# A change to a kernel

A Trainium2 kernel in Tile. Each change is traced through the code before it is run; then its result is given, and at the end why.

## The inputs

From the reference program:

~~~python
D_MODEL = 2048
BATCH = 1
SEQ = 512
DEPTH = 1
CONV_WIDTH = D_MODEL // 2
CONV_KERNEL = 31
POOL_WIDTH = D_MODEL // 2
POOL_WINDOWS = (2, 4, 8, 16)
N_POOL_GROUPS = len(POOL_WINDOWS)
POOL_GROUP = POOL_WIDTH // N_POOL_GROUPS
POOL_OUT_GROUP = D_MODEL // N_POOL_GROUPS
MAX_WINDOW = max(POOL_WINDOWS)
N_BRANCHES = 2
IN_COLS = 2 * CONV_WIDTH + POOL_WIDTH + N_BRANCHES * D_MODEL
FFN_HIDDEN = int(math.ceil(8 * D_MODEL / 3 / 256)) * 256
DEEPNORM_ALPHA = (2.0 * DEPTH) ** 0.25
DEEPNORM_BETA = (8.0 * DEPTH) ** -0.25
LN_EPS = 1e-5
kernel_name = "hybrid_conv_pool_gated_deepnorm"
_first_inputs = setup_inputs
_narrow_inputs = setup_inputs
_drawn_inputs = setup_inputs
def setup_inputs(seed: int = 0) -> dict:
    key = jax.random.key(seed)
    ks = jax.random.split(key, 17)
    L, D = DEPTH, D_MODEL
    f32 = jnp.float32
    nrm = lambda k, shape, s: jax.random.normal(k, shape, f32) * s
    return {
        "x": jax.random.normal(ks[0], (BATCH, SEQ, D), f32),
        "w_in": nrm(ks[1], (L, D, IN_COLS), D ** -0.5),
        "dw_kernel": nrm(ks[2], (L, CONV_KERNEL, CONV_WIDTH), CONV_KERNEL ** -0.5),
        "dw_bias": nrm(ks[3], (L, CONV_WIDTH), 0.02),
        "conv_ln_g": 1.0 + nrm(ks[4], (L, CONV_WIDTH), 0.02),
        "conv_ln_b": nrm(ks[5], (L, CONV_WIDTH), 0.02),
        "w_conv_out": nrm(ks[6], (L, CONV_WIDTH, D), CONV_WIDTH ** -0.5),
        "w_pool": nrm(ks[7], (L, N_POOL_GROUPS, POOL_GROUP, POOL_OUT_GROUP), POOL_GROUP ** -0.5),
        "pool_scale": 1.0 + nrm(ks[8], (L, D), 0.02),
        "w_out": nrm(ks[9], (L, D, D), D ** -0.5 * DEEPNORM_BETA),
        "ln1_g": 1.0 + nrm(ks[10], (L, D), 0.02),
        "ln1_b": nrm(ks[11], (L, D), 0.02),
        "w_ffn_in": nrm(ks[12], (L, D, 2 * FFN_HIDDEN), D ** -0.5),
        "w_ffn_out": nrm(ks[13], (L, FFN_HIDDEN, D), FFN_HIDDEN ** -0.5 * DEEPNORM_BETA),
        "ln2_g": 1.0 + nrm(ks[14], (L, D), 0.02),
        "ln2_b": nrm(ks[15], (L, D), 0.02),
    }
def setup_inputs(seed=0):
    import zlib
    import numpy as np
    out = dict(_first_inputs(seed))
    spreads = {}
    factors = {'dw_bias': 8.0,
     'conv_ln_g': 8.0,
     'conv_ln_b': 8.0,
     'pool_scale': 8.0,
     'ln1_g': 2.75,
     'ln1_b': 2.788,
     'ln2_g': 2.782,
     'ln2_b': 2.75}
    for name, (base, spread) in spreads.items():
        noise = np.random.default_rng([zlib.crc32(name.encode()), seed]).standard_normal(out[name].shape)
        drawn = base * np.exp(spread * noise) if base else spread * noise
        out[name] = __import__('jax').numpy.asarray(drawn.astype(out[name].dtype))
    for name, factor in factors.items():
        out[name] = (out[name] * factor).astype(out[name].dtype)
    return out
def setup_inputs(seed=0):
    out = dict(_narrow_inputs(seed))
    wider = {'conv_ln_g': 4.59, 'conv_ln_b': 4.26, 'pool_scale': 3.69, 'ln2_g': 3.12, 'ln2_b': 3.13}
    for name, times in wider.items():
        mean = out[name].mean()
        out[name] = (mean + times * (out[name] - mean)).astype(out[name].dtype)
    return out
def setup_inputs(seed=0):
    import zlib
    import numpy as np
    out = dict(_drawn_inputs(seed))
    spreads = {}
    factors = {}
    for name, (base, spread) in spreads.items():
        noise = np.random.default_rng([zlib.crc32(name.encode()), seed]).standard_normal(out[name].shape)
        drawn = base * np.exp(spread * noise) if base else spread * noise
        out[name] = __import__('jax').numpy.asarray(drawn.astype(out[name].dtype))
    for name, factor in factors.items():
        out[name] = (out[name] * factor).astype(out[name].dtype)
    return out
~~~

## The kernel

This version passes the check below. Parts that the changes do not touch are left out, as marked.

~~~python
from contextlib import ExitStack
import numpy as np
import concourse.bass as bass
import concourse.tile as tile
from concourse import mybir
from concourse._compat import with_exitstack
from concourse.masks import make_identity
F32 = mybir.dt.float32
F32R = mybir.dt.float32r
I32 = mybir.dt.int32
AF = mybir.ActivationFunctionType
ALU = mybir.AluOpType
PSUM = bass.MemoryType.PSUM
DRAM = bass.MemoryType.DRAM
P = 128
D = 2048
S = 512
H = S // 2
CW = 1024
TAPS = 31
HID = 5632
WINDOWS = (2, 4, 8, 16)
ALPHA = 2.0 ** 0.25
EPS = 1e-5
KT = D // P
# ... lines 26 to 33 stand in the diff
C_DWB = C_DW + 8 * TAPS
C_CG = C_DWB + 8
C_CB = C_CG + 8
C_PS = C_CB + 8
C_G1 = C_PS + 16
C_B1 = C_G1 + 16
# ... lines 40 to 49 stand in the diff
    pp = ctx.enter_context(tc.tile_pool(name="ps", bufs=8, space=PSUM))
    def pair(dt=F32, shape=(2, 512)):
# ... lines 52 to 57 stand in the diff
    make_identity(nc, ident)
    pr = const.tile([P, C_END], F32, name="pr")
    def col(c):
        return pr[:, c:c + 1]
    def f32(t):
        return t.bitcast(F32)
# ... lines 64 to 74 stand in the diff
    def stretch(ap, *lead):
        at = len(blocks)
        blocks.extend(ap[lead + (g,)] for g in range(ap.shape[len(lead)]))
        return at
    use = {}
    for g in range(4):
        use["glu", g] = stretch(w1, g)
    for g in range(PLAIN):
        use["gate", g] = stretch(w1, 4 + g)
    strassen = []
    strassen_order = [8, 9] + list(range(PLAIN, 8))
    for i, g in enumerate(strassen_order):
        use["gate", g] = stretch(wgs, i)
    strassen.append(range(use["gate", strassen_order[0]], len(blocks)))
    for g in range(4):
        use["yc", g] = stretch(wconv, g)
        use["yp", g] = stretch(wpool, g)
    for c in range(2):
        use["out", c] = stretch(wout, c)
# ... lines 94 to 105 stand in the diff
            use["fo", r, c] = len(blocks)
            blocks.extend(wfo[c, g] for g in range(g0, g0 + n))
        g0 += n
    def in_strassen(n):
        return any(n in r for r in strassen)
# ... lines 111 to 175 stand in the diff
    def spread(items, n):
        return [items[i * len(items) // n:(i + 1) * len(items) // n] for i in range(n)]
    def channel_major(at, n_blocks, hi, lo, ps=None, half=None, during=()):
        ps = ps or [bank() for _ in range(4)]
        sl = slice(0, 512) if half is None else slice(H * half, H * half + H)
        during = spread(during, n_blocks)
        for g in range(n_blocks):
            for f in during[g]:
                f()
            wh, wl = weights(at + g)
            for k in range(2):
                kt = 2 * g + k
                for c in range(4):
                    cs = slice(c * P, (c + 1) * P)
                    first = g == 0 and k == 0
                    last = g == n_blocks - 1 and k == 1
                    o = ps[c][:, sl]
                    nc.tensor.matmul(o, lhsT=wh[:, k, cs], rhs=hi[kt], start=first, stop=False)
                    nc.tensor.matmul(o, lhsT=wh[:, k, cs], rhs=lo[kt], start=False, stop=False)
                    nc.tensor.matmul(o, lhsT=wl[:, k, cs], rhs=hi[kt], start=False, stop=last)
        return ps
    def position_major(at, n_blocks, hi, lo, tbs, during=()):
        ps = {t: bank() for t in tbs}
        during = spread(during, n_blocks)
        for g in range(n_blocks):
            for f in during[g]:
                f()
            wh, wl = weights(at + g)
            for k in range(2):
                kt = 2 * g + k
                for t in tbs:
                    ts = slice(t * P, (t + 1) * P)
                    first = g == 0 and k == 0
                    last = g == n_blocks - 1 and k == 1
                    nc.tensor.matmul(ps[t], lhsT=hi[kt][:, ts], rhs=wh[:, k, :], start=first, stop=False)
                    nc.tensor.matmul(ps[t], lhsT=hi[kt][:, ts], rhs=wl[:, k, :], start=False, stop=False)
                    nc.tensor.matmul(ps[t], lhsT=lo[kt][:, ts], rhs=wh[:, k, :], start=False, stop=last)
        return ps
    def mean_rstd(stats):
        mv = small.tile([P, 2], F32, name="mv")
        nc.vector.bn_aggr(mv, stats)
        v = small.tile([P, 1], F32, name="v")
        nc.vector.tensor_scalar(v, mv[:, 1:2], EPS, None, op0=ALU.add)
        i = small.tile([P, 1], I32, name="i")
        nc.vector.tensor_scalar(i, v.bitcast(I32), 1, None, op0=ALU.logical_shift_right)
        vs = small.tile([P, 3], F32, name="vs")
        for k, f in enumerate((64.0, 16.0, 4.0)):
            nc.vector.tensor_scalar(vs[:, k:k + 1], v, f, None, op0=ALU.mult)
        y = small.tile([P, 1], F32, name="y")
        nc.vector.tensor_scalar(y.bitcast(I32), i, -1.0, float(0x5F3759DF - (3 << 23) - (1 << 31)),
                                op0=ALU.mult, op1=ALU.add)
        for k in range(3):
            t = small.tile([P, 1], F32, name="t")
            nc.vector.scalar_tensor_tensor(t, y, vs[:, k:k + 1], y, op0=ALU.mult, op1=ALU.mult)
            y2 = small.tile([P, 1], F32, name="y")
            nc.vector.scalar_tensor_tensor(y2, t, -3.0, y, op0=ALU.add, op1=ALU.mult)
# ... lines 232 to 234 left out
    def load_x(g):
        t = pair()
        for k in (0, 1) if g == 0 else (slice(0, 2),):
            nc.scalar.dma_start(t[:, k], xT[:, 2 * g:2 * g + 2][:, k])
        x_raw.append(t)
    def split_x(g):
        if g == 5:
            nc.scalar.dma_start(pr, prm)
        while len(x_raw) < min(KT // 2, g + 3):
            load_x(len(x_raw))
        h, l = pair(F32R), pair(F32R)
        for k in (0, 1) if g == 0 else (slice(0, 2),):
            if g == 0:
                nc.vector.tensor_copy(h[:, k], x_raw[g][:, k])
            else:
                nc.scalar.copy(h[:, k], x_raw[g][:, k])
            nc.vector.tensor_tensor(l[:, k], x_raw[g][:, k], f32(h[:, k]), op=ALU.subtract)
        xh.extend(halves([h]))
        xl.extend(halves([l]))
    def conv_taps(u, c):
# ... lines 255 to 257 left out
        def tap(s):
            nc.vector.scalar_tensor_tensor(acc[:, s:], u[:, :S - s], col(C_DW + c * TAPS + TAPS - 1 - s),
                                           acc[:, s:], op0=ALU.mult, op1=ALU.add)
        background.append(first)
        for s in range(1, TAPS):
            background.append(lambda s=s: tap(s))
# ... lines 264 to 270 left out
    for g in range(4):
        ps = channel_major(use["glu", g], 8, xh, xl, during=[lambda i=i: split_x(i) for i in range(8)] if g == 0 else ())
        u, acc = pair(), pair()
        for i in range(2):
            sg = unit()
            nc.scalar.activation(sg, ps[2 + i], AF.Sigmoid)
            nc.vector.tensor_tensor(u[:, i], ps[i], sg, op=ALU.mult)
            conv_taps((u[:, i], acc[:, i]), 2 * g + i)
        conv.extend(halves([acc]))
    gates = [[dram.tile([P, 2, 512], F32, name=f"gate{g}_{i}") for i in range(2)] for g in range(10)]
    acts = [dram.tile([P, 2, 512], F32, name=f"conv{i}") for i in range(4)]
    def take(t):
        r = pair()
# ... lines 284 to 286 left out
    def pool_pair(i):
# ... lines 288 to 292 left out
        def double():
            s, q, u = state
            n = pair()
            nc.vector.tensor_tensor(n[:, :, q:], s[:, :, q:], s[:, :, :S - q], op=ALU.add)
            nc.vector.tensor_copy(n[:, :, :q], s[:, :, :q])
            state[:] = n, 2 * q, u
        def finish():
            s, _, u = state
            for k in range(2):
                nc.vector.tensor_tensor(s[:, k, :w - 1], s[:, k, :w - 1],
                                        pr[:, C_RC + 16 * i:C_RC + 16 * i + w - 1], op=ALU.mult)
            nc.vector.scalar_tensor_tensor(s, s, 1.0 / w, u, op0=ALU.mult, op1=ALU.subtract)
            pooled[i] = [halves([t]) for t in split(s)]
        return [start] + [double] * (w.bit_length() - 1) + [finish]
    normed = {}
    def norm_conv(t):
        ts = slice(t * P, (t + 1) * P)
        b2 = [bank(), bank()]
        st = small.tile([P, 2, 6], F32, name="cst")
        for h in range(2):
            for c in range(4):
                nc.tensor.transpose(b2[h][:, c * P:(c + 1) * P], conv[4 * h + c][:, ts], ident)
            nc.vector.bn_stats(st[:, h, :], b2[h])
        mu, rs = mean_rstd(st)
        nm = small.tile([P, 1], F32, name="nm")
        nc.vector.scalar_tensor_tensor(nm, mu, -1.0, rs, op0=ALU.mult, op1=ALU.mult)
        for h in range(2):
            if t % 2 == 0:
                normed[t // 2, h] = pair()
            nc.scalar.activation(normed[t // 2, h][:, t % 2], b2[h], AF.Identity, bias=nm, scale=rs)
    def swish(c):
        s = pair()
        for i in range(2):
            b = bank()
            ks = slice((2 * c + i) % 4 * P, (2 * c + i) % 4 * P + P)
            for t in range(TB):
                nc.tensor.transpose(b[:, t * P:(t + 1) * P], normed[t // 2, c // 2][:, t % 2, ks], ident)
            nc.scalar.activation(s[:, i], b, AF.Silu, bias=col(C_CB + 2 * c + i), scale=col(C_CG + 2 * c + i))
        nc.gpsimd.dma_start(acts[c], s)
    sums_x, raw_x = {}, {}
    def load_sum_x(i):
        if i not in raw_x:
            raw_x[i] = pair(), pair()
            for j, r in zip((i, i + 4), raw_x[i]):
                nc.scalar.dma_start(r, xT[:, 2 * j:2 * j + 2])
    def sum_x(i):
        load_sum_x(i)
        r1, r2 = raw_x.pop(i)
        a11, a21, a12, a22 = (r[:, :, H * h:H * h + H] for r in (r1, r2) for h in range(2))
        for o, a, b, op in ((a22, a21, a22, ALU.add), (a21, a11, a21, ALU.subtract),
                            (a11, a22, a11, ALU.subtract), (a12, a12, a11, ALU.subtract)):
            nc.vector.tensor_tensor(o, a, b, op=op)
        sums_x[i] = split(r1), split(r2)
    def operand_x(n, g, j):
        if n in (1, 2, 4):
            kt, at = 2 * g + j + (0 if n == 1 else 8), (H if n == 4 else 0)
            return (t[kt][:, at:at + H] for t in (xh, xl))
        r, at = {6: (0, 0), 7: (0, H), 3: (1, 0), 5: (1, H)}[n]
        return (t[:, j, at:at + H] for t in sums_x[g][r])
    def products(ns, w, g, ps, operand):
        for n in ns:
            wh, wl = w[n]
            for j in range(2):
                h, l = operand(n, g, j)
                for p in range(2):
                    cs = slice(p * P, (p + 1) * P)
                    o = ps[n][:, p * H:(p + 1) * H]
                    first, last = g == 0 and j == 0 and p == 0, g == 3 and j == 1 and p == 1
# ... lines 361 to 368 stand in the diff
        lambda: (norm_conv(2), norm_conv(3), load_sum_x(0)),
        lambda: (swish(0), swish(1), load_sum_x(1)), lambda: (swish(2), swish(3), sum_x(0)),
        lambda: (load_sum_x(2), sum_x(1)), lambda: (load_sum_x(3), sum_x(2)), lambda: sum_x(3), lambda: None]
    for g in range(PLAIN):
        pg = channel_major(use["gate", g], 8, xh, xl, during=during[g])
        for i in range(2):
            m = pair()
            for k in range(2):
                nc.scalar.activation(m[:, k], pg[2 * i + k], AF.Sigmoid)
            nc.gpsimd.dma_start(gates[g][i], m)
    taken = {}
    def strassen_gates(s, during=()):
        ns = (1, 2, 6, 7, 3, 5, 4)
        ps = {n: bank() for n in ns}
        during = spread(during, 4)
        for g in range(4):
            for f in during[g]:
                f()
            products(ns, weights(use["gate", s] + g), g, ps, operand_x)
        a, b, c11, c12 = (unit() for _ in range(4))
        nc.scalar.copy(a, ps[1])
        add(c11, ps[2], a)
        add(a, ps[6], a)
        add(b, ps[7], a)
        add(c12, ps[3], a)
        add(c12, ps[5], c12)
        add(a, ps[5], b)
        add(b, ps[4], b)
        for t, i, h in ((c11, 0, 0), (c12, 1, 0), (a, 1, 1), (b, 0, 1)):
            if s < 8:
                nc.scalar.activation(t, t, AF.Sigmoid)
            nc.gpsimd.dma_start(gates[s][i][:, :, h * H:h * H + H], t.rearrange("p (k s) -> p k s", k=2))
    def take_gate(g):
        taken["gate", g] = [take(gates[g][i]) for i in range(2)]
    ah, al = [], []
    def take_act_conv(c):
        taken["conv", c] = take(acts[c])
    def split_act_conv(c):
        h, l = split(taken["conv", c])
        ah.extend(halves([h]))
        al.extend(halves([l]))
    last = (lambda: None, lambda: take_act_conv(0), lambda: (split_act_conv(0), take_act_conv(1)),
            lambda: (split_act_conv(1), take_act_conv(2)))
    for s in strassen_order:
        strassen_gates(s, last if s == strassen_order[-1] else ())
    mh, ml = [], []
    for g in range(4):
        during = [lambda: take_gate(g), lambda: None, lambda: take_gate(4 + g), lambda: None]
        if g == 0:
            during[:2] = lambda: (split_act_conv(2), take_act_conv(3)), lambda: (split_act_conv(3), take_gate(g))
        pools = spread(pool_pair(g), 3) + [[]]
        during = [lambda d=d, fs=fs: [f() for f in [d] + fs] for d, fs in zip(during, pools)]
        pc = channel_major(use["yc", g], 4, ah, al, during=during)
        for c, m in enumerate(halves(taken["gate", g])):
            nc.vector.tensor_tensor(m, pc[c], m, op=ALU.mult)
        py = channel_major(use["yp", g], 1, *pooled[g])
        for c, m in enumerate(halves(taken["gate", 4 + g])):
            nc.vector.scalar_tensor_tensor(m, py[c], col(C_PS + 4 * g + c), m, op0=ALU.mult, op1=ALU.mult)
        for m, mc in zip(taken["gate", 4 + g], taken["gate", g]):
            nc.vector.tensor_tensor(m, m, mc, op=ALU.add)
            h, l = split(m)
            mh.extend(halves([h]))
            ml.extend(halves([l]))
    hp = {}
    kept = [[dram.tile([P, 2, 512], F32, name=f"kept{t}_{i}") for i in range(2)] for t in range(TB)]
    st1 = [const.tile([P, NCH, 6], F32, name=f"st1_{t}") for t in range(TB)]
    def load_residual(i):
        for t in range(TB):
            r = pair()
            nc.scalar.dma_start(r, x[t * P:(t + 1) * P, i * 1024:(i + 1) * 1024].rearrange("p (c n) -> p c n", c=2))
            hp[t, 2 * i], hp[t, 2 * i + 1] = halves([r])
            hp[t, "pair", i] = r
    def residual(t, c, ps):
        nc.vector.scalar_tensor_tensor(hp[t, c], hp[t, c], ALPHA, ps, op0=ALU.mult, op1=ALU.add)
        nc.vector.bn_stats(st1[t][:, c, :], hp[t, c])
    af, ahi, alo = {}, {}, {}
    def norm1(t):
        mr = []
        half, at = t // 2, t % 2 * P
        def stats():
            mr.extend(mean_rstd(st1[t]))
        def chunk(c):
            nc.vector.tensor_scalar(hp[t, c], hp[t, c], mr[0], mr[1], op0=ALU.subtract, op1=ALU.mult)
            b = bank()
            for k in range(4):
                ks = slice(k * P, (k + 1) * P)
                nc.tensor.transpose(b[:, ks], hp[t, c][:, ks], ident)
            parts = half == 0 or c > 1
            if t % 2 == 0:
                af[half, c] = pair(shape=(4, H))
                if parts:
                    ahi[half, c], alo[half, c] = pair(F32R, (4, H)), pair(F32R, (4, H))
            h4 = af[half, c][:, :, at:at + P]
            if c % 2:
                for k in range(4):
                    kt = 4 * c + k
                    nc.scalar.activation(h4[:, k], b[:, k * P:(k + 1) * P], AF.Identity,
                                         bias=col(C_B1 + kt), scale=col(C_G1 + kt))
            else:
                g, beta = (pr[:, a + 4 * c:a + 4 * c + 4].unsqueeze(2).broadcast_to([P, 4, P]) for a in (C_G1, C_B1))
                nc.vector.tensor_tensor(h4, b.rearrange("p (k s) -> p k s", k=4), g, op=ALU.mult)
                nc.vector.tensor_tensor(h4, h4, beta, op=ALU.add)
            if parts:
                hi, lo = (a[half, c][:, :, at:at + P] for a in (ahi, alo))
                nc.scalar.copy(hi, h4)
                nc.gpsimd.tensor_tensor(lo, h4, f32(hi), op=ALU.subtract)
            if c % 2:
                nc.gpsimd.dma_start(kept[t][c // 2], hp[t, "pair", c // 2])
        return [stats] + [lambda c=c: chunk(c) for c in range(NCH)]
    load_residual(0)
    for c in range(2):
        ps = position_major(use["out", c], 8, mh, ml, range(TB))
        if c == 0:
            load_residual(1)
        for t in range(TB):
            residual(t, c, ps[t])
    for i in range(2):
        for c in (2, 3):
            ps = position_major(use["out", c, i], 8, mh, ml, (2 * i, 2 * i + 1), during=norm1(c - 2) if i else ())
            for t in (2 * i, 2 * i + 1):
                residual(t, c, ps[t])
    spilled = [dram.tile([P, 2, 512], F32, name=f"act{s}") for s in range(NSUB)]
# ... lines 491 to 551 stand in the diff
            return
        t = pair()
        nc.sync.dma_start(t, spilled[s])
        act[s] = t
    def split_act(s):
# ... lines 557 to 564 stand in the diff
        for k in range(2):
            nc.sync.dma_start(t[:, k], rows[i, 2 * c + k].broadcast_to([P, 512]))
        return t
    g1, b1 = {}, {}
    def restore(t, i):
        if i not in g1:
            g1[i], b1[i] = row(0, i), row(1, i)
        r = pair()
        nc.sync.dma_start(r, kept[t][i])
        nc.vector.tensor_tensor(r, r, g1[i], op=ALU.mult)
        nc.vector.tensor_tensor(r, r, b1[i], op=ALU.add)
        h = hp[t, "pair", i]
        nc.vector.scalar_tensor_tensor(h, r, ALPHA, h, op0=ALU.mult, op1=ALU.add)
    def accumulate(r, t, c, ps):
        if r == 0:
            if c % 2 == 0:
                hp[t, "pair", c // 2] = pair()
                hp[t, c], hp[t, c + 1] = halves([hp[t, "pair", c // 2]])
            nc.scalar.copy(hp[t, c], ps)
        else:
            nc.vector.tensor_tensor(hp[t, c], hp[t, c], ps, op=ALU.add)
        if r == len(FO_RUNS) - 1:
            nc.vector.bn_stats(st2[t][:, c, :], hp[t, c])
    def norm2(t):
        mr = []
        def stats():
            mu, rs = mean_rstd(st2[t])
            nm = small.tile([P, 1], F32, name="nm")
            if t == TB - 1:
                nc.vector.tensor_scalar(nm, mu, -1.0, None, op0=ALU.mult)
            else:
                nc.vector.scalar_tensor_tensor(nm, mu, -1.0, rs, op0=ALU.mult, op1=ALU.mult)
            mr.extend((mu, rs, nm))
        def chunk(c):
            mu, rs, nm = mr
            z = hp[t, c]
            g, b = g2[c // 2][:, c % 2], b2[c // 2][:, c % 2]
            if t == TB - 1 or t == TB - 2 and c > 1:
                if t == TB - 1 and c > 1:
                    nc.scalar.activation(z, z, AF.Identity, bias=nm)
                    nc.gpsimd.tensor_tensor(z, z, g, op=ALU.mult)
                else:
                    nc.vector.scalar_tensor_tensor(z, z, mu, g, op0=ALU.subtract, op1=ALU.mult)
                nc.vector.scalar_tensor_tensor(z, z, rs, b, op0=ALU.mult, op1=ALU.add)
            else:
                nc.scalar.activation(z, z, AF.Identity, bias=nm, scale=rs)
                nc.gpsimd.tensor_tensor(z, z, g, op=ALU.mult)
# ... lines 612 to 623 stand in the diff
                during = [lambda s=s: split_act(s) for s in (nxt[m:] if c == NCH - 1 else nxt[:m])]
            elif r in (1, 2):
                during = [lambda t=t, c=c: restore(t, r - 1) for t in (2 * c, 2 * c + 1)]
            ps = {t: bank() for t in range(TB)}
            steps = spread(during, n)
            for g in range(n):
                for f in steps[g]:
                    f()
                wh, wl = weights(use["fo", r, c] + g)
                hi, lo = act[g0 + g]
                for k in range(2):
                    for t in range(TB):
                        ts = slice(t * P, (t + 1) * P)
                        first, last = g == 0 and k == 0, g == n - 1 and k == 1
                        nc.tensor.matmul(ps[t], lhsT=hi[k][:, ts], rhs=wh[:, k, :], start=first, stop=False)
                        nc.tensor.matmul(ps[t], lhsT=hi[k][:, ts], rhs=wl[:, k, :], start=False, stop=False)
                        nc.tensor.matmul(ps[t], lhsT=lo[k][:, ts], rhs=wh[:, k, :], start=False, stop=last)
            for t in range(TB):
                accumulate(r, t, c, ps[t])
        g0 += n
        if r == len(FO_RUNS) - 3:
            g2, b2 = ([row(i, k) for k in range(2)] for i in (2, 3))
    r = len(FO_RUNS) - 1
    w = {}
    due = [()] * NCH
    for t in range(TB):
        ts = slice(t * P, (t + 1) * P)
        for c in range(NCH):
            b = bank()
            for g in range(FO_RUNS[r]):
                if (c, g) not in w:
                    w[c, g] = weights(use["fo", r, c] + g)
                wh, wl = w[c, g]
                hi, lo = act[g0 + g]
                for k in range(2):
                    first, last = g == 0 and k == 0, g == FO_RUNS[r] - 1 and k == 1
                    nc.tensor.matmul(b, lhsT=hi[k][:, ts], rhs=wh[:, k], start=first, stop=False)
                    nc.tensor.matmul(b, lhsT=hi[k][:, ts], rhs=wl[:, k], start=False, stop=False)
                    nc.tensor.matmul(b, lhsT=lo[k][:, ts], rhs=wh[:, k], start=False, stop=last)
            accumulate(r, t, c, b)
            for f in due[c]:
                f()
        due = spread(norm2(t), NCH)
    for fs in due:
        for f in fs:
            f()
def _granules(w, cols):
    k = w.shape[0]
    w = w.reshape(k // 256, 2, P, w.shape[1])
    return np.stack([w[..., c].transpose(0, 2, 1, 3) for c in cols])
# ... lines 674 to 679 stand in the diff
           ln1_g, ln1_b, w_ffn_in, w_ffn_out, ln2_g, ln2_b):
    import concourse.bacc as bacc
    from concourse.bass_utils import run_bass_kernel_spmd
    x2 = np.asarray(x)[0]
    r = lambda at, n: np.arange(at, at + n)
    runs = lambda at, n: [r(at + 512 * i, 512) for i in range(n)]
    pairs = lambda at, n, shift: [np.concatenate((r(at + 256 * i, 256), r(at + shift + 256 * i, 256))) for i in range(n)]
    gate_runs = runs(3 * CW, 8)
    prm = np.zeros((P, C_END), np.float32)
    prm[:, C_DW:C_DWB] = np.asarray(dw_kernel)[0].T.reshape(8, P, TAPS).transpose(1, 0, 2).reshape(P, 8 * TAPS)
    for at, v in ((C_DWB, dw_bias), (C_CG, conv_ln_g), (C_CB, conv_ln_b), (C_PS, pool_scale),
                  (C_G1, ln1_g), (C_B1, ln1_b)):
        v = _by_tile(np.asarray(v)[0])
        prm[:, at:at + v.shape[1]] = v
    for i, w in enumerate(WINDOWS):
        prm[:, C_RC + 16 * i:C_RC + 16 * i + w - 1] = w / np.arange(1, w, dtype=np.float32)
    arrays = {
        "xT": x2.T.reshape(KT, P, S).transpose(1, 0, 2),
        "x": x2,
        "w1": _granules(np.asarray(w_in)[0], pairs(0, 4, CW) + gate_runs[:PLAIN]),
        "wgs": np.concatenate([_strassen_granules(np.asarray(w_in)[0][:, c].reshape(D, 2, 1, 256)) for c in runs(2 * CW, 2) + gate_runs[PLAIN:]]),
# ... lines 701 to 707 stand in the diff
    }
    arrays = {n: np.ascontiguousarray(a) for n, a in arrays.items()}
    nc = bacc.Bacc("TRN2", target_bir_lowering=False, num_devices=1)
    args = {n: nc.dram_tensor(n, a.shape, mybir.dt.from_np(a.dtype), kind="ExternalInput").ap()
            for n, a in arrays.items()}
    out = nc.dram_tensor("out", (S, D), F32, kind="ExternalOutput").ap()
    with tile.TileContext(nc) as tc:
        block_kernel(tc, out=out, **args)
    r = run_bass_kernel_spmd(nc, [arrays], core_ids=[0])
    return r.results[0]["out"].reshape(1, S, D)
~~~

## The check

Each version is built for the chip and then run in the instruction-level simulator with its race detector on. The run must end, and the outputs must be finite and agree with the reference within bounds. A version can fail by a data race, a semaphore race, a deadlock, NaN or inf, wrong values, a read of memory that it has not written, or a refusal by the build. The simulator fills memory that was never written with NaN and refuses most reads of bytes that still belong to an earlier tile. Tile gives a tile its slot at its first write; tiles of one tag take their slots in the order in which the code first writes them, while other ready work may be reordered; a deadlock over slots is found when the kernel is built.

## Change 1, to the kernel above

~~~diff
--- before.py
+++ after.py
@@ -26,8 +26,10 @@
 TB = S // P
 NCH = D // 512
 NSUB = HID // 256
+NG = HID // 512
+KH = KT // 2
 FO_RUNS = (5, 5, 5, 5, 2)
-EARLY = 3
+EARLY = 2
 PLAIN = 3
 TAPS_AHEAD = 6
 C_DW = 0
@@ -40,10 +42,10 @@
 C_RC = C_B1 + 16
 C_END = C_RC + 4 * 16
 @with_exitstack
-def block_kernel(ctx, tc, xT, x, w1, wgs, wpool, wconv, wout, wfs, wfo, prm, rows, out):
+def block_kernel(ctx, tc, xT, x, w1, wgs, wpool, wconv, wout, wfq, wfo, prm, rows, out):
     nc = tc.nc
     const = ctx.enter_context(tc.tile_pool(name="const", bufs=1))
-    dp = ctx.enter_context(tc.tile_pool(name="pairs", bufs=46))
+    dp = ctx.enter_context(tc.tile_pool(name="pairs", bufs=34))
     up = ctx.enter_context(tc.tile_pool(name="units", bufs=10))
     small = ctx.enter_context(tc.tile_pool(name="small", bufs=3))
     dram = ctx.enter_context(tc.tile_pool(name="dram", bufs=1, space=DRAM))
@@ -52,6 +54,19 @@
         return dp.tile([P, *shape], dt, tag="d", name="d")
     def unit(dt=F32, shape=(512,)):
         return up.tile([P, *shape], dt, tag="u", name="u")
+    weight_pool = ExitStack()
+    wp = [weight_pool.enter_context(tc.tile_pool(name="weights", bufs=12)), None]
+    ctx.enter_context(weight_pool)
+    def weight_pair(dt=F32, shape=(2, 512)):
+        if wp[1] is not None:
+            return quad(dt, shape)
+        return wp[0].tile([P, *shape], dt, tag="w", name="w")
+    def quad(dt=F32, shape=(4, 512)):
+        return wp[1].tile([P, *shape], dt, tag="q", name="q")
+    def to_quads():
+        if wp[1] is None:
+            weight_pool.close()
+            wp[1] = weight_pool.enter_context(tc.tile_pool(name="quads", bufs=6))
     def bank():
         return pp.tile([P, 512], F32, tag="ps", name="ps")
     ident = const.tile([P, P], F32, name="ident")
@@ -64,11 +79,16 @@
     def split_into(hi, lo, src, engine=None):
         nc.scalar.copy(hi, src)
         (engine or nc.vector).tensor_tensor(lo, src, f32(hi), op=ALU.subtract)
-    def split(src, engine=None):
+    def split(src, engine=None, new=None):
         shape = src.shape[1:]
-        hi, lo = pair(F32R, shape), pair(F32R, shape)
+        new = new or pair
+        hi, lo = new(F32R, shape), new(F32R, shape)
         split_into(hi, lo, src, engine)
         return hi, lo
+    def split_one(src):
+        q = quad(F32R, (2, *src.shape[1:]))
+        split_into(q[:, 0], q[:, 1], src)
+        return q[:, 0], q[:, 1]
     def halves(ts):
         return [t[:, i, :] for t in ts for i in range(2)]
     blocks = []
@@ -94,12 +114,21 @@
     for i in range(2):
         for c in (2, 3):
             use["out", c, i] = stretch(wout, c)
-    for s in range(EARLY):
-        use["fe", s] = len(blocks)
-        blocks.extend(wfs[s, g, 0] for g in range(4))
-    for s in range(NSUB):
-        use["fs", s] = stretch(wfs, s)
-    strassen.append(range(use["fs", 0], len(blocks)))
+    kinds = {}
+    def stage(kind, g):
+        use[kind, g] = len(blocks)
+        if kind == "3":
+            new = [wfq[g, k:k + 2, :, 1].rearrange("k p n -> p k n") for k in range(0, KH, 2)]
+        else:
+            new = [wfq[g, k, :, {"early": 2, "plain": 1, "sums": 0}[kind]:] for k in range(KH)]
+        kinds.update((len(blocks) + i, kind) for i in range(len(new)))
+        blocks.extend(new)
+    feed = len(blocks)
+    for g in range(EARLY):
+        stage("early", g)
+    for g in range(NG):
+        stage("3" if g < EARLY else "plain", g)
+        stage("sums", g)
     g0 = 0
     for r, n in enumerate(FO_RUNS):
         for c in range(NCH):
@@ -111,65 +140,93 @@
     raw, ready = {}, {}
     AHEAD_DMA, AHEAD = 3, 2
     def load(n):
-        if n < len(blocks) and n not in raw:
-            src = blocks[n]
-            if in_strassen(n):
-                ts = [pair(shape=(2, 2, 256)) for _ in range(2)]
-                for i in range(2):
-                    nc.sync.dma_start(ts[i], src[i])
-                raw[n] = ts
+        if n >= len(blocks) or n in raw:
+            return
+        src = blocks[n]
+        if n >= feed:
+            if any(m not in ready for m in range(at_work[0], feed)):
                 return
-            t = pair(shape=src.shape[1:])
-            for k in (0, 1) if n == 0 else (slice(0, 2),):
-                nc.sync.dma_start(t[:, k], src[:, k])
-            raw[n] = t
+            to_quads()
+        if in_strassen(n):
+            ts = [weight_pair(shape=(2, 2, 256)) for _ in range(2)]
+            for i in range(2):
+                nc.sync.dma_start(ts[i], src[i])
+            raw[n] = ts
+            return
+        t = weight_pair(shape=src.shape[1:])
+        for k in (0, 1) if n == 0 else (slice(0, src.shape[1]),):
+            nc.sync.dma_start(t[:, k], src[:, k])
+        raw[n] = t
     def prepare(n):
         if n >= len(blocks) or n in ready:
             return
         load(n)
+        if n not in raw:
+            return
         t = raw[n]
         raw[n] = None
         if in_strassen(n):
-            ready[n] = combine(t, 0 <= n - use["fs", 0] < 4 * EARLY)
-            return
-        hi, lo = pair(F32R, t.shape[1:]), pair(F32R, t.shape[1:])
-        for k in range(2) if n == 0 else (slice(0, 2),):
-            split_into(hi[:, k], lo[:, k], t[:, k])
-        ready[n] = hi, lo
-    def combine(t, early):
+            ready[n] = combine(t)
+        elif kinds.get(n) == "sums":
+            ready[n] = combine_quad(t)
+        elif kinds.get(n) == "plain":
+            h, l = split(t, new=quad)
+            ready[n] = {p: (h[:, i], l[:, i]) for i, p in enumerate((3, 2, 1))}
+        elif kinds.get(n) == "early":
+            h, l = split_one(t)
+            ready[n] = {p: (h[:, i], l[:, i]) for i, p in enumerate((2, 1))}
+        elif n >= use["fo", len(FO_RUNS) - 1, 0]:
+            ready[n] = split(t)
+        elif n >= feed:
+            ready[n] = split_one(t)
+        else:
+            hi, lo = weight_pair(F32R, t.shape[1:]), weight_pair(F32R, t.shape[1:])
+            for k in range(2) if n == 0 else (slice(0, 2),):
+                split_into(hi[:, k], lo[:, k], t[:, k])
+            ready[n] = hi, lo
+    def combine(t):
         b1, b2 = t
         b11, b21, b12, b22 = b1[:, 0], b1[:, 1], b2[:, 0], b2[:, 1]
         t1, t4, t3, t2 = b11, b21, b12, unit(shape=(2, 256))
-        sub = lambda o, p, q: nc.vector.tensor_tensor(o, p, q, op=ALU.subtract)
-        if not early:
-            h1, l1 = split(b1)
+        h1, l1 = split(b1, new=weight_pair)
         sub(t1, b12, b11)
         sub(t3, b22, b12)
         sub(t2, b22, t1)
         sub(t4, b21, t2)
         h2, l2 = unit(F32R, (2, 256)), unit(F32R, (2, 256))
         split_into(h2, l2, t2)
-        h3, l3 = split(b2)
-        h4, l4 = split(b1)
-        ops = {6: (h2, l2), 7: (h3[:, 0], l3[:, 0]), 3: (h3[:, 1], l3[:, 1]),
-               5: (h4[:, 0], l4[:, 0]), 4: (h4[:, 1], l4[:, 1])}
-        if not early:
-            ops.update({1: (h1[:, 0], l1[:, 0]), 2: (h1[:, 1], l1[:, 1])})
-        return ops
+        h3, l3 = split(b2, new=weight_pair)
+        h4, l4 = split(b1, new=weight_pair)
+        return {6: (h2, l2), 7: (h3[:, 0], l3[:, 0]), 3: (h3[:, 1], l3[:, 1]),
+                5: (h4[:, 0], l4[:, 0]), 4: (h4[:, 1], l4[:, 1]), 1: (h1[:, 0], l1[:, 0]), 2: (h1[:, 1], l1[:, 1])}
+    def combine_quad(t):
+        w12, w22, w21, w11 = (t[:, i] for i in range(4))
+        add(w11, w11, w12)
+        add(w12, w12, w22)
+        add(w22, w22, w11)
+        add(w21, w21, w22)
+        h, l = split(t, new=quad)
+        return {p: (h[:, i], l[:, i]) for i, p in enumerate((7, 6, 4, 5))}
+    def add(o, p, q):
+        nc.vector.tensor_tensor(o, p, q, op=ALU.add)
+    def sub(o, p, q):
+        nc.vector.tensor_tensor(o, p, q, op=ALU.subtract)
     background = []
     per_step = [TAPS_AHEAD]
+    at_work = [0]
     def weights(n):
         s = in_strassen(n)
-        ahead = 1 if s or in_strassen(n + 1) else 4 if n >= use["fo", len(FO_RUNS) - 2, NCH - 1] else AHEAD
+        at_work[0] = n
+        ahead = 1 if s or in_strassen(n + 1) or n in kinds else AHEAD
         for i in range(ahead + 1):
             prepare(n + i)
-        for i in range(ahead + 1, ahead + 1 + (1 if s else AHEAD_DMA)):
+        for i in range(ahead + 1, ahead + 1 + (1 if s else 2 if n in kinds else AHEAD_DMA)):
             load(n + i)
             if in_strassen(n + i):
                 break
         for _ in range(min(per_step[0], len(background))):
             background.pop(0)()
-        return ready.pop(n)
+        return ready[n]
     def flush():
         while background:
             background.pop(0)()
@@ -361,8 +418,6 @@
                     nc.tensor.matmul(o, lhsT=wh[:, j, cs], rhs=h, start=first, stop=False)
                     nc.tensor.matmul(o, lhsT=wh[:, j, cs], rhs=l, start=False, stop=False)
                     nc.tensor.matmul(o, lhsT=wl[:, j, cs], rhs=h, start=False, stop=last)
-    def add(o, p, q):
-        nc.vector.tensor_tensor(o, p, q, op=ALU.add)
     during = [()] * PLAIN
     during[PLAIN - 1] = [
         lambda: (flush(), norm_conv(0), norm_conv(1)),
@@ -491,61 +546,101 @@
     sums = {}
     def sum_s(i):
         a11, a12, a21, a22 = (0, i), (0, i + 2), (1, i), (1, i + 2)
-        def step(n, o, a, b, op):
-            nc.vector.tensor_tensor(af[o], af[a], af[b], op=op)
-            sums[n, i] = split(af[o], nc.gpsimd)
-        return [lambda: step(1, a22, a21, a22, ALU.add), lambda: step(3, a21, a11, a21, ALU.subtract),
-                lambda: step(2, a11, a22, a11, ALU.subtract), lambda: step(4, a12, a12, a11, ALU.subtract)]
-    def operand(n, g, j):
-        i, k = (2 * g + j) // 4, (2 * g + j) % 4
+        def step(n, o, a, b):
+            sub(af[o], af[a], af[b])
+            sums[n, i] = split(af[o])
+        return [lambda: step(5, a22, a21, a22), lambda: step(7, a21, a21, a11),
+                lambda: step(6, a11, a11, a22), lambda: step(3, a12, a12, a11)]
+    def operand(n, kk, t):
+        i, k = kk // 4, kk % 4
+        ts = slice(t * P, (t + 1) * P)
         if n in (1, 2, 4):
             half, shift = {1: (0, 0), 2: (0, 2), 4: (1, 2)}[n]
             h, l = ahi[half, i + shift], alo[half, i + shift]
         else:
-            h, l = sums[{3: 4, 5: 1, 6: 2, 7: 3}[n], i]
-        return h[:, k], l[:, k]
-    def gate1(ps, a, c11):
-        nc.scalar.copy(a, ps[1])
-        add(c11, ps[2], a)
+            h, l = sums[n, i]
+        return h[:, k, ts], l[:, k, ts]
+    def quarter(ps, w, ns, kk):
+        for n in ns:
+            wh, wl = w[n]
+            for t in range(2):
+                h, l = operand(n, kk, t)
+                o = ps[n, t]
+                nc.tensor.matmul(o, lhsT=h, rhs=wh, start=kk == 0, stop=False)
+                nc.tensor.matmul(o, lhsT=h, rhs=wl, start=False, stop=False)
+                nc.tensor.matmul(o, lhsT=l, rhs=wh, start=False, stop=kk == KH - 1)
+    def run_stage(kind, g, ns, during=()):
+        ps = {(n, t): bank() for n in ns for t in range(2)}
+        during = spread(during, KH)
+        for kk in range(KH):
+            for f in during[kk]:
+                f()
+            if kind == "3":
+                h, l = weights(use[kind, g] + kk // 2)
+                w = {3: (h[:, kk % 2], l[:, kk % 2])}
+            else:
+                w = weights(use[kind, g] + kk)
+            quarter(ps, w, ns, kk)
+        return ps
+    kept_sums = {}
+    def after_first(g, ps):
+        a, c11 = [unit(), unit()], pair()
+        for t in range(2):
+            nc.scalar.copy(a[t], ps[1, t])
+            add(c11[:, t], ps[2, t], a[t])
         nc.scalar.activation(c11, c11, AF.Silu)
-    early = {}
-    def first_products(s, during):
-        ps = {n: bank() for n in (1, 2)}
-        during = spread(during, 4)
-        for g in range(4):
-            for f in during[g]:
-                f()
-            h, l = weights(use["fe", s] + g)
-            products((1, 2), {1: (h[:, 0], l[:, 0]), 2: (h[:, 1], l[:, 1])}, g, ps, operand)
-        early[s] = pair()
-        gate1(ps, early[s][:, 0], early[s][:, 1])
-    def strassen_ffn(s, during=()):
-        ns = (6, 7, 3, 5, 4) if s < EARLY else (1, 2, 6, 7, 3, 5, 4)
-        ps = {n: bank() for n in ns}
-        during = spread(during, 4)
-        for g in range(4):
-            for f in during[g]:
-                f()
-            products(ns, weights(use["fs", s] + g), g, ps, operand)
-        b, c12 = unit(), unit()
-        if s < EARLY:
-            a, c11 = early[s][:, 0], early[s][:, 1]
+        kept_sums[g] = a, c11
+    def after_third(ps):
+        p3 = [unit(), unit()]
+        for t in range(2):
+            nc.scalar.copy(p3[t], ps[3, t])
+        return p3
+    def after_sums(g, ps, p3):
+        a, c11 = kept_sums[g]
+        v7, c22 = pair(), [unit(), unit()]
+        for t in range(2):
+            sub(a[t], ps[6, t], a[t])
+            add(v7[:, t], ps[7, t], a[t])
+        for t in range(2):
+            add(c22[t], ps[5, t], v7[:, t])
+            add(a[t], ps[5, t], a[t])
+        for t in range(2):
+            sub(v7[:, t], ps[4, t], v7[:, t])
+        nc.scalar.activation(v7, v7, AF.Silu)
+        for t in range(2):
+            add(p3[t], p3[t], a[t])
+            nc.vector.tensor_tensor(c11[:, t], c11[:, t], p3[t], op=ALU.mult)
+        for t in range(2):
+            nc.vector.tensor_tensor(v7[:, t], v7[:, t], c22[t], op=ALU.mult)
+        kept_sums[g] = c11, v7
+    def turn(g, i):
+        o = pair()
+        for j in range(2):
+            b = bank()
+            ks = slice((2 * i + j) * P, (2 * i + j + 1) * P)
+            for t in range(TB):
+                nc.tensor.transpose(b[:, t * P:(t + 1) * P], kept_sums[g][t // 2][:, t % 2, ks], ident)
+            nc.scalar.copy(o[:, j], b)
+        nc.gpsimd.dma_start(spilled[2 * g + i], o)
+    early_steps = spread(norm1(2) + norm1(3) + sum_s(0) + sum_s(1), EARLY)
+    for g, fs in enumerate(early_steps):
+        after_first(g, run_stage("early", g, (1, 2), fs))
+    waiting = []
+    for g in range(NG):
+        if g < EARLY:
+            p3 = after_third(run_stage("3", g, (3,)))
         else:
-            a, c11 = unit(), unit()
-            gate1(ps, a, c11)
-        add(a, ps[6], a)
-        add(b, ps[7], a)
-        add(c12, ps[3], a)
-        add(c12, ps[5], c12)
-        nc.vector.tensor_tensor(c11, c11, c12, op=ALU.mult)
-        add(a, ps[5], b)
-        add(b, ps[4], b)
-        nc.scalar.activation(b, b, AF.Silu)
-        nc.vector.tensor_tensor(b, b, a, op=ALU.mult)
-        for i, t in enumerate((c11, b)):
-            nc.gpsimd.dma_start(spilled[s][:, :, i * H:(i + 1) * H], t.rearrange("p (k s) -> p k s", k=2))
-    for s, fs in enumerate(spread(norm1(2) + norm1(3) + sum_s(0) + sum_s(1), EARLY)):
-        first_products(s, fs)
+            fs = [lambda: None] * 8
+            slots = [4, 6] if len(waiting) == 1 else [4, 5, 6, 7]
+            for at, (w, i) in zip(slots, [(w, i) for w in waiting for i in range(2)]):
+                fs[at] = lambda w=w, i=i: turn(w, i)
+            waiting = []
+            ps = run_stage("plain", g, (1, 2, 3), fs)
+            after_first(g, ps)
+            p3 = after_third(ps)
+        ps = run_stage("sums", g, (6, 7, 5, 4))
+        after_sums(g, ps, p3)
+        waiting.append(g)
     act = {}
     def take_act(s):
         if s in act or s >= NSUB:
@@ -557,8 +652,6 @@
         take_act(s)
         h, l = split(act[s])
         act[s] = halves([h]), halves([l])
-    for s in range(NSUB):
-        strassen_ffn(s, (lambda: None, lambda: None, lambda: take_act(0), lambda: split_act(0)) if s == NSUB - 1 else ())
     st2 = [const.tile([P, NCH, 6], F32, name=f"st2_{t}") for t in range(TB)]
     def row(i, c):
         t = pair()
@@ -612,12 +705,13 @@
                 nc.gpsimd.tensor_tensor(z, z, b, op=ALU.add)
             (nc.scalar if c % 2 else nc.sync).dma_start(out[t * P:(t + 1) * P, c * 512:(c + 1) * 512], z)
         return [stats] + [lambda c=c: chunk(c) for c in range(NCH)]
+    split_act(0)
     g0 = 0
     for r, n in enumerate(FO_RUNS[:-1]):
         for c in range(NCH):
             during = []
             if c == 0 and r == 0:
-                during = [lambda s=s: split_act(s) for s in range(1, n)]
+                during = [lambda s=s: split_act(s) for s in range(1, n)] + [lambda i=i: turn(NG - 1, i) for i in range(2)]
             elif c >= NCH - 2:
                 nxt = range(g0 + n, g0 + n + FO_RUNS[r + 1])
                 m = len(nxt) // 2
@@ -674,6 +768,9 @@
 def _strassen_granules(w):
     w = w.reshape(2, 4, 2, P, *w.shape[1:])
     return w.transpose(5, 1, 4, 3, 0, 2, 6)
+def _quads(w):
+    w = w.reshape(2, KH, P, 2, -1, 512).transpose(4, 1, 2, 0, 3, 5)
+    return np.stack([w[:, :, :, k, c] for k, c in ((0, 1), (1, 1), (1, 0), (0, 0))], axis=3)
 def _by_tile(v):
     return v.reshape(-1, P).T
 def kernel(x, w_in, dw_kernel, dw_bias, conv_ln_g, conv_ln_b, w_conv_out, w_pool, pool_scale, w_out,
@@ -701,7 +798,7 @@
         "wpool": np.stack([_granules(w, runs(0, 1))[0] for w in np.asarray(w_pool)[0]]),
         "wconv": _granules(np.asarray(w_conv_out)[0], runs(0, 4)),
         "wout": _granules(np.asarray(w_out)[0], runs(0, 4)),
-        "wfs": _strassen_granules(np.asarray(w_ffn_in)[0].reshape(D, 2, NSUB, 256)),
+        "wfq": _quads(np.asarray(w_ffn_in)[0]),
         "wfo": _granules(np.asarray(w_ffn_out)[0], runs(0, 4)),
         "prm": prm,
         "rows": np.stack([np.asarray(v)[0] for v in (ln1_g, ln1_b, ln2_g, ln2_b)]).reshape(4, NCH, 1, 512),
~~~

### Trace

1. The diff, in its order.
 - Constants: NG=11, KH=8, EARLY=2. The signature takes `wfq` instead of `wfs`.
 - Pools: `pairs` goes 46→34. New `weights` has 12 slots (tag w); `quads` has 6 slots (tag q) and replaces it at `to_quads()`.
 - `split` gets `new`; `split_one` puts hi and lo in one quad.
 - Blocks: `stage` lists early, "3"/plain and sums blocks; `feed` and `kinds` mark them.
 - `load`, `prepare`, `combine`, `combine_quad`, `weights`: new tags, new look-ahead, `return ready[n]`.
 - `add` moves up.
 - FFN input: new sums, a position-major product of [128,512] per bank, `after_*`, `turn`, new stage loop.
 - FFN output: `split_act(0)` first, and `turn(NG-1, i)` in run 0.
 - Host: `_quads`.

2. Space. `pairs` is 34×4096=139264 B and `weights` is 12×4096=49152, together 188416, exactly the old 46×4096. The largest quad is (4,512) fp32 = 8192 B, and six make 49152. Units, const and small tiles are unchanged, so the SBUF total equals that of the passing version in both phases.

3. Are names defined before use? `add` and `sub` are defined in the outer function before any call of `combine` or `strassen_gates`. `use["fo", len(FO_RUNS) - 1, 0]` is filled before the first `prepare`. All uses of `wfs`, `"fs"` and `"fe"` are removed with their functions.

4. Layout of `wfq`. The reshape gives (2, 8, P, 2, 11, 512), and the transpose gives [g, kh, p, K-half, column-half, n]. The stack order is B12, B22, B21, B11. "early" takes `2:` = B21,B11, mapped to (2,1). "plain" takes `1:` = B22,B21,B11, mapped to (3,2,1). "3" takes index 1 = B22, two kh per block, shape [P,2,512], read as `h[:, kk % 2]`. All match P1=A11·B11, P2=A12·B21, P3=(..)·B22.

5. Is the algebra right? `combine_quad` leaves w11=B11+B12 (5), w12=B12+B22 (7), w22=B11+B12+B22 (6), w21=the sum of all four (4). `sum_s` gives 5: A21−A22; 7: A21−A11; 6: A11−A21+A22; 3: A12−A11+A21−A22.
 - Q6−P1+Q5+Q3 = A11·B12+A12·B22 = C12.
 - V=Q6−P1+Q7 = −A21·B11+A22(B11+B12+B22).
 - V+Q5 = A21·B12+A22·B22 = C22, and Q4−V = A21·B11+A22·B21 = C21.
 `after_sums` reads `a` into `v7` before `add(a[t], ps[5, t], a[t])`, and `c22` reads `v7` before it is overwritten. Silu falls on C11 and C21, the gate columns. Correct.

6. Operands. `operand` for n=4 reads `ahi[1, 2..3]`, written because `parts = half == 0 or c > 1`. Early products read only half 0. The 18 deferred steps split 9+9 over two early stages, so all sums are traced before the first "3".

7. PSUM. Early uses 4 banks plus one for each `norm1` chunk in its `during`, "3" 2, plain 6 plus one or two for `turn`, sums 8 with no `during`. Each (n,t) owns a bank, with `start=kk == 0` and one group there, so no `first_mm` clears another group's bits. The Trainium skill's PSUM page puts that clear at the bank times the quadrants, which is why one group per bank suffices. Each VectorE op has one PSUM input.

8. `turn`. `kept_sums[g][t // 2][:, t % 2, ks]` is position tile t and hidden tile 2i+j. The result goes to `spilled[2 * g + i][:, j]`, which matches `wfo`'s 256-row blocks. Groups 0 and 1 use steps 4–7 of g=2; group 10 is turned in run 0, and blocks 20,21 are read only for run 4.

9. Weight slots in the Strassen gates. At `weights(n)`: ready n holds 6, raw n+1 holds 2, and six more are wanted, 14 against 12. Does it lock? h1,l1,h3,l3 take the 4 free slots; raw b2 is then free for h4; l4 waits for the matmuls of n. Those read only ready n, x operands and banks whose writers or readers are all traced earlier. They proceed, so this is a delay, not a cycle. Plain blocks with only plain blocks in the look-ahead need at most about 10.

10. Quad slots. In plain/sums, at `prepare(n+1)`: ready n 2, raw n+1 and n+2, new h,l 2, total 6. Then raw n+3 takes the slot of raw n+1. In the output runs: ready n, n+1, n+2 plus raw n+2..n+4 = 6. At the feed boundary raw0,1,2, ready0, raw3, ready1 make 6, and raw4 takes raw0's slot.

11. `pairs` with 34. Gates: x parts 16, sums_x 12, raw 2, new 4 = 34 at `sum_x(3)`; fits. FFN input: half parts 12 + sums 16 = 28, c11 and v7 of two groups 4, one `turn` output = 33. Last run: weights 16, hp 8, act 4, g2/b2 4 = 32. Fits.

12. The tight place is `norm1(0)` under c=2, i=1: mh/ml 16, hp 8 less the one sent to `kept[0][0]`, af/ahi/alo 12: 35 against 34. The last, `alo[0,3]`, waits. Its relief is `hp[0,"pair",1]`, freed by the `kept[0][1]` DMA, traced after `lo` on the same gpsimd. Is that a cycle? The DMA needs only the normalised hp, already written by VectorE, so it is ready work and can be scheduled before `lo`, whose slot is missing. No dependence ties it to `lo`, so this closes on the stated reordering.

13. Swap of pools. `to_quads` runs only when `any(m not in ready for m in range(at_work[0], feed))` is false, first at n=feed−3. All weight tiles are written by then, but the matmuls of feed−3..feed−1 are traced after the close and read them. A release depends on all accessors of its tile and is generated after tracing, so the first quad DMA should wait for those matmuls. They need nothing in a quad. Whether the builder accepts reads after a pool closes is not in the printed lines.

14. `ready[n]` kept: "3" calls `weights` twice per block, and `prepare` returns on `n in ready`. The retained reference adds no access.

15. Weighing. Algebra, layout, banks and slots close. The riskiest access is the late matmul read of closed `weights` tiles, covered by releases that depend on every accessor and by the `not in ready` guard. Second is the one-slot shortage in step 12, relieved by a ready DMA. A pass is expected; deadlock is the main alternative.

Verdict before the run: it passes the check (chance of passing: 73 in 100).

### Result

The version passed the check.

## Why change 1 passed

A near version deadlocked:

~~~text
DeadlockException: Deadlock detected!
Tile q_16638 (needed by I-16639, InstTensorCopy from kernel.py::80) is waiting for a slot of tag 'q' (without tag= or offset=, a tile's tag is its name) of pool 'quads' (bufs=6); all of that tag's slots are held by q_16558, q_16561, q_16593, q_16596, q_16627, q_16630.
If the tiles on a line above must be live at the same time, raise bufs= for their tag or give some of them another tag.
  line 809, in kernel: with tile.TileContext(nc) as tc:
~~~

From that version to this one:

~~~diff
--- before.py
+++ after.py
@@ -176,4 +176,6 @@
             h, l = split_one(t)
             ready[n] = {p: (h[:, i], l[:, i]) for i, p in enumerate((2, 1))}
+        elif n >= use["fo", len(FO_RUNS) - 1, 0]:
+            ready[n] = split(t)
         elif n >= feed:
             ready[n] = split_one(t)
~~~

The easiest place to break is the last output run. Its loop runs `t` outside `c` and keeps `w[c, g] = weights(...)`, so all 4×2=8 weight blocks stay live until the last `t`. Tag q has 6 slots.

`elif n >= use["fo", len(FO_RUNS) - 1, 0]:` with `ready[n] = split(t)` puts those hi and lo parts into `pairs`. That makes 16 tiles, plus 8 of hp, 4 of act and 4 of g2/b2: 32 of 34. Quads then hold only the raw loads, each freed once split.

Without that branch, each block falls to `split_one(t)` and keeps one quad for its parts. By the look-ahead, blocks 0, 1 and 2 are ready and blocks 3, 4 and 5 are raw: six slots. The copy for block 3 needs a seventh. Its raw slot cannot be freed before it is split, and blocks 0 to 2 are read again up to the last `t`.

The message shows this shape: an InstTensorCopy needs q_16638 while six q tiles hold every slot. That these are three ready and three raw is likely; the message does not say. The rule that a tile keeps its slot until its last reader has run comes from the code and the message.

On a chip. No chip run of this version is shown, and a pass in the simulator leaves that open.

The trace in hindsight. The forecast was right. 

Step 11 holds the deciding fact, "weights 16": 8 blocks × 2 tiles in `pairs`, and 16+8+4+4=32. Step 10's six quads holds for the first four output runs: 2 ready, 3 raw, 1 new. It does not treat the last run, where ready parts leave tag q, and no step says that eight blocks would not fit in six quads.

Step 12's 16+7+12=35 against 34 recounts correctly. It rested on ready work being reordered, and the pass settles that doubt for the build. Step 13 left open whether the builder accepts reads after `weight_pool.close()`; the clean run settles that for the build and the simulator.

To carry over. When weight parts move to a pool with few slots, count for each loop nest how many blocks stay live to the last pass, plus the raw loads ahead; a final run that reuses every block needs its own sum.
